# A change to a kernel

A Trainium2 kernel in raw Bass. Each change is traced through the code before it is run; then its result is given, and at the end why.

## The inputs

From the reference program:

~~~python
D_MODEL = 1024
BATCH = 1
SEQ = 256
DEPTH = 2
HEAD_DIM = 64
ROPE_DIM = HEAD_DIM // 4
ROPE_THETA = 500000.0
NORM_EPS = 1e-6
Q_BLOCK = 128
A_HEADS = D_MODEL // 128
A_WIDTH = A_HEADS * HEAD_DIM
A_PATTERNS = ((128, 1), (512, 4), (2048, 16))
B_WIDTH = D_MODEL - A_WIDTH
B_GROUP = 16
B_GROUPS = B_WIDTH // B_GROUP
B_STATE = 64
DT_MIN = 1e-3
DT_MAX = 1e-1
C_HEADS = D_MODEL // HEAD_DIM
C_NOPE = HEAD_DIM - ROPE_DIM
C_VDIM = HEAD_DIM
C_LATENT = D_MODEL // 4
IDX_HEADS = 8
IDX_DIM = 64
TOPK_MAX = 256
C_SPLITS = (C_HEADS * ROPE_DIM, C_HEADS * C_NOPE, C_LATENT, ROPE_DIM, IDX_HEADS * IDX_DIM, IDX_DIM)
C_IN = sum(C_SPLITS) + IDX_HEADS
FF_DENSE = ((8 * D_MODEL // 3 + 127) // 128) * 128
N_EXPERTS = 8
TOP_K_EXPERTS = 2
FF_EXPERT = 7 * D_MODEL // 2
kernel_name = 'hybrid_dilated_s5_dsa_moe_adaln'
~~~

The reference program's inputs, by name, type and shape:

~~~text
x: float32 [1, 256, 1024]
c: float32 [1, 1024]
w_ada: float32 [2, 1024, 6144]
b_ada: float32 [2, 6144]
g_mix: float32 [2, 1024]
g_ffn: float32 [2, 1024]
g_final: float32 [1024]
e_w_in: float32 [1, 1024, 2048]
e_w_out: float32 [1, 1024, 1024]
s5_a_re: float32 [1, 32, 64]
s5_a_im: float32 [1, 32, 64]
s5_log_dt: float32 [1, 32]
s5_b_re: float32 [1, 32, 64, 16]
s5_b_im: float32 [1, 32, 64, 16]
s5_c_re: float32 [1, 32, 16, 64]
s5_c_im: float32 [1, 32, 16, 64]
s5_d: float32 [1, 32, 16]
s5_w_glu: float32 [1, 512, 512]
s5_b_glu: float32 [1, 512]
ff_w_gate: float32 [1, 1024, 2816]
ff_w_up: float32 [1, 1024, 2816]
ff_w_down: float32 [1, 2816, 1024]
o_w_in: float32 [1, 1024, 1880]
o_w_out: float32 [1, 1024, 1024]
mla_g_kv: float32 [1, 256]
mla_w_uk: float32 [1, 256, 16, 48]
mla_w_uv: float32 [1, 256, 16, 64]
moe_w_router: float32 [1, 1024, 8]
moe_b_router: float32 [1, 8]
moe_w_gate: float32 [1, 8, 1024, 3584]
moe_w_up: float32 [1, 8, 1024, 3584]
moe_w_down: float32 [1, 8, 3584, 1024]
~~~

## The kernel

This version passes the check below. Parts that the changes do not touch are left out, as marked.

~~~python
import numpy as np
from contextlib import ExitStack
import concourse.bass as bass
from concourse import mybir
F32 = mybir.dt.float32
F32R = mybir.dt.float32r
U32 = mybir.dt.uint32
I32 = mybir.dt.int32
ALU = mybir.AluOpType
ACT = mybir.ActivationFunctionType
AX = mybir.AxisListType
P = 128
D = 1024
S = 256
NT = S // P
KD = D // P
# ... lines 17 to 35 left out
E = 8
# ... lines 37 to 40 left out
NCI = 4
# ... lines 42 to 50 left out
OVER = P
NLEV = 8
TWO_PI = (6.28125, 0.0019353071693331, 1.0253131677018246e-11)
C_ID, C_ONE, C_TRI = 0, P, 2 * P
# ... lines 55 to 61 left out
C_HM = C_SIN + NT * HALF
C_TOK = C_HM + 2
C_SEL = C_TOK + 2
NC = C_SEL + 1
# ... lines 66 to 94 left out
class Steps:
    def __init__(self, eng, sem):
        self.eng, self.sem, self.n = eng, sem, 0
# ... lines 98 to 102 left out
    def wait(self):
        if self.reg is None:
            self.eng.wait_ge(self.sem, self.n)
        else:
            self.eng.wait_ge(self.sem, self.reg * self.per + self.n)
    def enter(self, reg, first, per):
        self.reg, self.per, self.at = reg, per, self.n
        self.n -= first * per
    def leave(self, first, turns):
        assert self.n + first * self.per == self.at + self.per, (self.n, self.at, self.per)
        self.n = self.at + turns * self.per
        self.reg = None
def trunk(nc, A, out):
    ctx = ExitStack()
    with ctx:
        def sb(name, shape, dt=F32):
            return ctx.enter_context(nc.sbuf_tensor(name, shape, dt))
        def sem(name):
            return ctx.enter_context(nc.semaphore(name))
        cst = sb("cst", [P, NC])
# ... lines 123 to 127 left out
        bias_rows = sb("bias_rows", [P, P])
# ... lines 129 to 134 left out
        w_r = sb("w_r", [P, KD, E])
        b_r = sb("b_r", [P, E])
        g_kv = sb("g_kv", [P, 2])
        top_i = sb("top_i", [P, NT, E], U32)
        job_tab = sb("job_tab", [P, 3 * E], I32)
        AT_UT, AT_ADA, AT_WIDE, AT_WORK = 0, KD * S, KD * S + 6 * D, KD * S + 6 * D + 2 * SLOT
# ... lines 141 to 144 left out
        uT = at("uT", AT_UT, [P, KD, S])
# ... lines 146 to 151 left out
        ps = [ctx.enter_context(nc.psum_tensor(f"ps{i}", [P, 512], F32)) for i in range(8)]
        ident = cst[:, C_ID:C_ID + P]
        ones = cst[:, C_ONE:C_ONE + P]
        tri = cst[:, C_TRI:C_TRI + P]
        sel_col = cst[:, C_SEL:C_SEL + 1]
        def iota(n):
            return cst[:, C_IOTA:C_IOTA + n]
# ... lines 159 to 236 left out
        late_in = sem("late_in")
# ... lines 238 to 242 left out
        dve_steps, act_steps, pool_steps = sem("dve_steps"), sem("act_steps"), sem("pool_steps")
# ... lines 244 to 254 left out
        tables_ready = sem("tables_ready")
# ... lines 256 to 268 left out
        router_done = sem("router_done")
        gap_ready = sem("gap_ready")
        gap_exp = sem("gap_exp")
        member_ready = sem("member_ready")
        pos_done = sem("pos_done")
        sel_ready = sem("sel_ready")
# ... lines 275 to 281 left out
        e_ready = sem("e_ready")
# ... lines 283 to 339 left out
        mid_e = cst[:, C_CNT:C_CNT + 512]
        sel = cst[:, C_ONE:C_ONE + NT * P].rearrange("p (t s) -> p t s", t=NT)
        selT = at("selT", AT_WORK + W3.at, [P, S], F32R)
        W3.take(S)
        info = W3.take(NT, 2)
        slot_info = W3.take(2)
        cur = W3.take(NT, 2)
        lg = W3.take(NT, E)
        top = W3.take(NT, E)
        rt = bias_rows[:, 0:NT * 48].rearrange("p (t i) -> p t i", t=NT)
# ... lines 350 to 355 stand in the diff
        stream = []
        fills = [0] * NS1
        users = {"weights": 0, "ada": 0, "split": 0}
        last = [None] * NS1
# ... lines 360 to 393 left out
        def ff_pieces(kind, b, slot, n=FW):
            if kind in ("gate", "up"):
                return [(block_ap(slot, KD, n), kp(A["ff_w_" + kind][0])[:, :, bass.ds(b * FW, n)])]
            return [(block_ap(slot, n // P, D), kp(A["ff_w_down"][0, bass.ds(b * FW, n), :]))]
        FFK = ("gate", "down", "up")
        ff_slot = {k: (n_item[0] + j) % NS0 for k, j in (("gate", 0), ("up", 1), ("down", 3))}
# ... lines 400 to 402 left out
        ff_first = ff_static(("gate", "up"), 0)
# ... lines 404 to 451 left out
        moe_c0 = users["split"]
        moe_fill0 = list(fills)
        moe_items = [("gate", 0), ("up", 0)]
        for b in range(1, MB):
            moe_items += [("gate", b), ("up", b), ("down", b - 1)]
# ... lines 457 to 466 left out
        def moe_chunk(slot, c):
# ... lines 468 to 516 left out
        def _(sp):
            def load(entry):
                slot, pieces, before = entry
                if before is not None:
                    sp.wait_ge(used[before[0]], before[1])
                for dst, src in pieces:
                    sp.dma_start(dst, src).then_inc(fill[slot], 16)
            def small(name, src):
                at_, n = rows_at[name]
                sp.dma_start(vec_rows[at_:at_ + n, :], src.rearrange("o (k p) -> (o k) p", p=P)).then_inc(rows_in, 16)
# ... lines 527 to 530 left out
            sp.dma_start(bias_rows[0:BROWS, :], A["b_ada"].rearrange("l (k p) -> (l k) p", p=P)).then_inc(bias_in, 16)
            for e in static_before[:n_first]:
                load(e)
            sp.dma_start(cst[:, P:C_COS], A["consts"][:, P:C_COS]).then_inc(tables_in, 16)
            for e in static_before[n_first:]:
                load(e)
            def ff_load(k, b, n=FW):
                pieces = ff_pieces("down", b - 1, ff_slot[k]) if k == "down" else ff_pieces(k, b, ff_slot[k], n)
                for dst, src in pieces:
                    sp.dma_start(dst, src).then_inc(fill[ff_slot[k]], 16)
            for k in FFK:
                sp.wait_ge(used[ff_last1[k][0]], ff_last1[k][1])
# ... lines 543 to 545 left out
            with sp.Fori(0, FB - 3) as i:
                for k in FFK:
                    sp.wait_ge(lo_ready, i * CB + (ff_chunks1 + ff_chunk[k] + NCI))
                    ff_load(k, i + 2)
            for k in FFK:
                sp.wait_ge(lo_ready, (FB - 3) * CB + (ff_chunks1 + ff_chunk[k] + NCI))
# ... lines 552 to 554 left out
            def moe_load(m, e):
                kind, b = moe_items[m]
                s = m % NS1
                if kind == "down":
                    src = A["moe_w_down"][0, bass.ds(e, 1), b * 512:(b + 1) * 512, :]
                    sp.dma_start(block_ap(s, 4, D), src.rearrange("e (k p) n -> p (e k) n", p=P)).then_inc(fill[s], 16)
                else:
                    src = A["moe_w_" + kind][0, bass.ds(e, 1), :, b * 512:(b + 1) * 512]
                    sp.dma_start(block_ap(s, KD, 512), src.rearrange("e (k p) n -> p (e k) n", p=P)).then_inc(fill[s], 16)
# ... lines 564 to 570 stand in the diff
                sp.wait_ge(lo_ready, e * CE + (moe_c0 + NCI * (m - NS1 + 1)))
            with sp.Fori(0, E - 1) as e:
                for m in range(NS1, NI):
                    moe_wait(m, e)
# ... lines 575 to 581 left out
            sp.wait_ge(tables_ready, 1)
            with sp.If(sp.value_load(job_tab[0:1, 2 * E:2 * E + 1], min_val=0, max_val=E) > 0):
                with sp.Fori(0, E) as e:
                    n_e = sp.value_load(job_tab[0:1, bass.ds(e, 1)], min_val=0, max_val=S)
                    with sp.If(n_e > OVER):
                        job = sp.value_load(job_tab[0:1, bass.ds(e + E, 1)], min_val=E, max_val=2 * E)
# ... lines 588 to 590 left out
            for t in range(NT):
                sp.wait_ge(y_final, t + 1)
                sp.dma_start(out_tok[:, t, :], final_y[:, t, :]).then_inc(out_stored, 16)
            sp.wait_ge(out_stored, 16 * NT)
        @block.gpsimd
        def _(pool):
            step = Steps(pool, pool_steps)
            par = lambda i: s5_p[:, i, :]
            def mul(o, a, b):
                step.wait()
                return step(nc.gpsimd.tensor_tensor(o, a, b, ALU.mult))
            def add(o, a, b):
                step.wait()
                return step(nc.gpsimd.tensor_tensor(o, a, b, ALU.add))
            def sub(o, a, b):
                step.wait()
                return step(nc.gpsimd.tensor_tensor(o, a, b, ALU.subtract))
            def affine(o, a, m, b):
                step.wait()
                return step(nc.gpsimd.tensor_scalar(o, a, m, b, ALU.mult, ALU.add))
            with nc.allow_non_contiguous_dma(reason="small parameters"):
                pool.dma_start(w_r[:, :, :], A["moe_w_router"][0].rearrange("(k p) e -> p k e", p=P)).then_inc(late_in, 16)
                pool.dma_start(b_r[:, :], A["moe_b_router"].broadcast_to([P, E])).then_inc(late_in, 16)
# ... lines 614 to 624 left out
            step.wait()
            nc.gpsimd.tensor_tensor(par(DEN), par(DEN), par(T2), ALU.add).then_inc(s5_den, 1)
            pool.wait_ge(cs_ready, 1)
            def power(n):
# ... lines 629 to 633 left out
                step.wait()
                nc.gpsimd.tensor_scalar(powers[:, n + 1, 1, :], par(T2), 2.0, 0.0, ALU.mult, ALU.add).then_inc(powers_ready, 1)
# ... lines 636 to 641 left out
            for i, (x, y, op) in enumerate(((0, 1, ALU.subtract), (1, 0, ALU.add))):
                mul(s5_t, f(FI), b_in[:, y, :, :])
                mul(b_bar[:, i, :, :], f(FR), b_in[:, x, :, :])
                step.wait()
# ... lines 646 to 661 left out
            pool.dma_start(gate_row[:, 0, :], A["g_final"].unsqueeze(0).broadcast_to([P, D])).then_inc(late_in, 16)
        @block.tensor
        def _(pe):
            mm = nc.tensor.matmul
# ... lines 666 to 670 left out
            def mm3(o, xh, xl, wh, wl, start, stop):
                mm(o, xh, wh, start=start, stop=False)
# ... lines 673 to 705 left out
            def gate_of(i, part, bank):
                pe.wait_ge(part_ready, i + 1)
                mm(ps[bank][:, :], sel_col.broadcast_to([P, P]), part, start=True, stop=True).then_inc(mod_summed, 1)
# ... lines 709 to 760 left out
            mm(ps[6][:, 0:G_S5], row_one, row_dt, start=True, stop=True).then_inc(dt_ready, 1)
# ... lines 762 to 1028 left out
            def logits(pr):
# ... lines 1030 to 1033 left out
                for t in range(NT):
                    for i in range(2):
                        r = slice(HD * i, HD * i + HD)
                        w = mm(ps[2 + i][:, KOFF[t]:KOFF[t] + KEYS[t]], qiT[r, pr, t * P:(t + 1) * P], kiT[r, 0:KEYS[t]],
# ... lines 1038 to 1059 left out
            for i in range(4):
                t, half = i // 2, i % 2
                for k in range(2):
                    w = mm(ps[4 + i][:, 0:384], ckvT[:, k, t * P:(t + 1) * P], uk_ap[:, k, half * 384:(half + 1) * 384],
# ... lines 1064 to 1068 left out
            for i in range(4):
                t, half = i // 2, i % 2
                for k in range(2):
                    w = mm(ps[i][:, :], ckvT[:, k, t * P:(t + 1) * P], uv_ap[:, k, half * 512:(half + 1) * 512],
# ... lines 1073 to 1118 left out
            def o_out_part(n, t):
                ap, got = o_out[n]
                arrived(got)
                for k in range(KD):
                    w = mm(ps[4 + 2 * n + t][:, :], ctxT[:, k, t * P:(t + 1) * P], ap[:, k, :], start=k == 0, stop=k == KD - 1)
                w.then_inc(mix_out_done, 1)
# ... lines 1125 to 1131 stand in the diff
            pe.wait_ge(gate_ready, 6)
            o_out_part(0, 0)
            o_out_part(1, 0)
            o_out_part(0, 1)
# ... lines 1136 to 1153 stand in the diff
                        o = ps[6 + bank][:, k * P:(k + 1) * P]
                        d = slice((4 * bank + k) * P, (4 * bank + k + 1) * P)
# ... lines 1156 to 1161 stand in the diff
            eh = lambda k, t: e_hi[:, k, :]
            el = lambda k, t: e_lo[:, k, :]
            UF = FB * NT
            def expert(job, g, gather_next):
                def unit(b):
                    return job * MB + (UF + b)
                def chunks(kind, b):
# ... lines 1169 to 1174 stand in the diff
                    pe.wait_ge(mid_ready, unit(b) + 1)
                    for i in range(4):
                        w = tr(ps[2][:, i * P:(i + 1) * P], mid_e[:, i * P:(i + 1) * P])
                    w.then_inc(midT_done, 1)
                def down(b, cs=range(NCI)):
                    pe.wait_ge(midT_ready, unit(b) + 1)
                    for c in cs:
                        pe.wait_ge(lo_ready, chunks("down", b) + (c + 1))
                        for half in range(2):
                            n = slice(half * 512, (half + 1) * 512)
# ... lines 1185 to 1191 stand in the diff
                    if b == 0:
                        pe.wait_ge(mid_ready, unit(0))
                    if b == 1:
                        pe.wait_ge(selT_ready, job + 1)
# ... lines 1196 to 1205 left out
                    if b == 3 and gather_next:
                        pe.wait_ge(scatter_added, job * 4 + 4)
                        gather(g + 1)
# ... lines 1209 to 1211 left out
                down(MB - 1)
            def scatter(t, banks):
                for half in range(2):
                    n = slice(half * 512, (half + 1) * 512)
# ... lines 1216 to 1222 stand in the diff
            n_over = pe.value_load(job_tab[0:1, 2 * E:2 * E + 1], min_val=0, max_val=E)
            with pe.If(n_over > 0):
                with pe.Fori(0, E) as e:
                    n_e = pe.value_load(job_tab[0:1, bass.ds(e, 1)], min_val=0, max_val=S)
                    with pe.If(n_e > OVER):
                        job = pe.value_load(job_tab[0:1, bass.ds(e + E, 1)], min_val=E, max_val=2 * E)
                        pe.wait_ge(scatter_added, job * 4)
                        gather(job + 1)
                        expert(job, job + 1, False)
# ... lines 1232 to 1236 left out
        def _(act):
# ... lines 1238 to 1251 left out
            act.dma_start(cst[:, C_COS:], A["consts"][:, C_COS:]).then_inc(consts_in, 16)
# ... lines 1253 to 1270 left out
            def pads():
                act.wait_ge(s5_in, 16 * 4)
                act.wait_ge(consts_in, 16)
                for i in range(2):
                    for g in range(2):
                        fn(c_pad[:, i, :, g * P_S5:(g + 1) * P_S5], c_in[:, i, :, :], ACT.Copy,
                           scale=cst[:, C_HM + g:C_HM + g + 1]).then_inc(s5_pads, 1)
# ... lines 1278 to 1297 left out
            def rms(src, junk, width, t):
                step(fn(junk, src, ACT.Square, accum_out=stat[:, t:t + 1]))
                step.wait()
# ... lines 1301 to 1314 left out
            def norm_first_out():
                act.wait_ge(mod_ready, 1)
                for k in (0, 1, 4, 5):
                    act.wait_ge(hnT_done, k // 2 + 1)
                    fn(uT[:, k, :], ps[k // 2][:, (k % 2) * S:(k % 2 + 1) * S], ACT.Identity, scale=mod_a[:, 0, k:k + 1],
# ... lines 1320 to 1327 left out
            def norm_hi(n, t):
                norm_out(n, t, 4)
                act.wait_ge(uT_ready, KD * (2 * n + t))
                for half in range(2):
                    ks, ts = slice(4 * half, 4 * half + 4), slice(t * P, (t + 1) * P)
                    fn(x_hi[:, ks, ts], uT[:, ks, ts], ACT.Copy).then_inc(x_hi_ready, 1)
# ... lines 1334 to 1422 left out
            def item_high(q, slot, value, chunk, chunks=range(NCI)):
                arrived(slot, value)
                for c in chunks:
                    high(q + c, c, *chunk(slot, c))
# ... lines 1427 to 1450 left out
            item_high(ff_first["up"][2], *ff_first["up"][:2], ff_chunk_of(FW))
# ... lines 1452 to 1454 left out
            with act.Fori(0, FB - 2) as i:
# ... lines 1456 to 1460 left out
            item_high(ff_last["down"][2], *ff_last["down"][:2], ff_half_chunk)
            roots()
            def o_high(it, chunks=range(NCI)):
                n, (slot, value, q) = it
                item_high(q, slot, value, ff_chunk_of(n), chunks)
# ... lines 1466 to 1546 left out
                if pair:
                    head_out(n - 1, ctxT, pair - 1)
            head_out(A_HEADS + C_HEADS - 1, ctxT, C_HEADS // 2 - 1)
            roots()
            for t in range(NT):
# ... lines 1552 to 1573 stand in the diff
                              job * (16 * PER) + (moe_fill0[m % NS1] + 16 * (m // NS1 + 1)), moe_chunk, cs)
                def silu_of(b):
                    act.wait_ge(chunk_done, job * CE + (moe_c0 + NCI * (moe_at["gate", b] + 1)))
                    act.wait_ge(midT_done, job * MB + (UF + b))
                    fn(mid_e[:, :], ps[0][:, :], ACT.Silu).then_inc(silu_done, 1)
                def midT_high_of(b):
# ... lines 1580 to 1589 stand in the diff
                        convert("up", b, (2, 3))
                        y_high(job, 1)
                    else:
                        convert("up", b)
                    if b == 4 and gather_next:
                        slots_in(g + 1)
                    if b:
                        midT_high_of(b - 1)
                        convert("down", b - 1, (0, 1))
                        silu_of(b)
                        convert("down", b - 1, (2, 3))
                convert("down", MB - 1, (0,))
                midT_high_of(MB - 1)
                convert("down", MB - 1, (1,))
                if gather_next:
                    act.wait_ge(chunk_done, job * CE + (moe_c0 + NCI * (moe_at["up", MB - 1] + 1)))
                    slots_high(g + 1)
                convert("down", MB - 1, (2, 3))
            def y_high(job, half):
# ... lines 1609 to 1617 stand in the diff
            with act.If(n_over > 0):
                with act.Fori(0, E) as e:
                    n_e = act.value_load(job_tab[0:1, bass.ds(e, 1)], min_val=0, max_val=S)
                    with act.If(n_e > OVER):
                        job = act.value_load(job_tab[0:1, bass.ds(e + E, 1)], min_val=E, max_val=2 * E)
                        slots_in(job + 1)
                        slots_high(job + 1)
                        expert(job, job + 1, False)
# ... lines 1626 to 1629 left out
        def _(dve):
# ... lines 1631 to 1633 left out
            def chained(ins):
                step(ins)
                step.wait()
            V.memset(row_one, 1.0)
            V.memset(eps[:, :], EPS).then_inc(eps_ready, 1)
            def columns(i, layer, summed, bank):
# ... lines 1640 to 1642 left out
                V.scalar_tensor_tensor(mod_a[:, i, :], m[:, 1, :], 1.0, g_col[:, 2 * i + layer, :], ALU.add,
                                       ALU.mult).then_inc(mod_ready, 1)
            def low(q, c, src, n=P):
                dve.wait_ge(hi_ready, q + 1)
                f = src.free_size()
                V.tensor_tensor(w_lo[0:n, c, 0:f], src, w_hi[0:n, c, 0:f].bitcast(F32), ALU.subtract).then_inc(lo_ready, 1)
            def item_low(q, slot, chunk, chunks=range(NCI)):
                for c in chunks:
                    low(q + c, c, *chunk(slot, c))
# ... lines 1652 to 1657 left out
            def norm_first_out():
                for k in (2, 3, 6, 7):
                    dve.wait_ge(hnT_done, k // 2 + 1)
                    V.tensor_scalar(uT[:, k, :], ps[k // 2][:, (k % 2) * S:(k % 2 + 1) * S], mod_a[:, 0, k:k + 1],
                                    mod_b[:, 0, k:k + 1], ALU.mult, ALU.add).then_inc(uT_ready, 1)
            def norm_out(n, t, base=0):
                m = n % 2
                dve.wait_ge(hnT_done, 4 * n + 2 * t + 2)
                for k in range(4, KD):
                    V.tensor_scalar(uT[:, k, t * P:(t + 1) * P], ps[base + 2 * t + 1][:, (k - 4) * P:(k - 3) * P],
                                    mod_a[:, m, k:k + 1], mod_b[:, m, k:k + 1], ALU.mult, ALU.add).then_inc(uT_ready, 1)
            def norm_split(n, t):
                norm_out(n, t, 4)
                for half in range(2):
                    dve.wait_ge(x_hi_ready, 4 * (n - 1) + 2 * t + half + 1)
                    ks, ts = slice(4 * half, 4 * half + 4), slice(t * P, (t + 1) * P)
                    V.tensor_tensor(x_lo[:, ks, ts], uT[:, ks, ts], x_hi[:, ks, ts].bitcast(F32), ALU.subtract).then_inc(x_ready, 1)
            def rope(dst, src, t, n, sem_):
# ... lines 1676 to 1679 left out
                chained(V.tensor_tensor(dst[:, :, 0:HALF], a, b, ALU.subtract))
                step(V.tensor_tensor(a, x2, cos(t, n), ALU.mult))
                chained(V.tensor_tensor(b, x1, sin(t, n), ALU.mult))
                V.tensor_tensor(dst[:, :, HALF:ROPE], a, b, ALU.add).then_inc(sem_, 1)
            def heads(ap, n):
                return ap.rearrange("p (h d) -> p h d", h=n)
            def mask_max(n, neg):
# ... lines 1687 to 1690 left out
                for t in range(NT):
                    c = slice(KOFF[t], KOFF[t] + KEYS[t])
                    step(V.tensor_tensor_reduce(out=sm[:, q, c], in0=ps[n % 2][:, c], in1=neg[:, c], scale=1.0, scalar=NEG,
                                                op0=ALU.add, op1=ALU.max, accum_out=stat[:, 6 + 2 * q + t:7 + 2 * q + t]))
                step.wait()
                V.tensor_scalar(stat[:, 12 + 2 * q:14 + 2 * q], stat[:, 6 + 2 * q:8 + 2 * q], -SC, None,
                                ALU.mult).then_inc(max_ready, 1)
            def weights_sum(n, l1):
# ... lines 1699 to 1701 left out
                if not l1:
                    for t in range(NT):
                        x = sm[:, q, KOFF[t]:KOFF[t] + KEYS[t]]
                        c = cst[:, C_CNT + KOFF[t]:C_CNT + KOFF[t] + KEYS[t]]
                        step(V.tensor_tensor_reduce(out=x, in0=x, in1=c, scale=1.0, scalar=0.0, op0=ALU.mult, op1=ALU.add,
                                                    accum_out=den[:, t:t + 1]))
                    step.wait()
                V.reciprocal(rden, den).then_inc(rden_ready, 1)
            def residual(t, gates, m, banks, base=None):
                dve.wait_ge(gate_ready, gates)
                for n in range(2):
# ... lines 1713 to 1717 left out
                    V.tensor_tensor(x, x, y, ALU.add).then_inc(h_ready, 1)
# ... lines 1719 to 1722 left out
            V.tensor_scalar(par(KK), par(ANG), 1 / (2 * np.pi), ROUND, ALU.mult, ALU.add).then_inc(s5_x, 1)
# ... lines 1724 to 1736 left out
            V.tensor_scalar(powers[:, 0, 0, :], par(CS), -2.0, 1.0, ALU.mult, ALU.add).then_inc(cs_ready, 1)
# ... lines 1738 to 1789 left out
            def turn(j):
# ... lines 1791 to 1795 left out
                step.wait()
# ... lines 1797 to 1799 left out
                V.tensor_tensor(s5_v[:, 1, :], bu[:, 1, :], rotB[:, 0, :], ALU.subtract).then_inc(bu_used, 1)
                step.wait()
# ... lines 1802 to 1812 left out
            def y_before_gelu(t):
                dve.wait_ge(y_part_done, 4 * t + 4)
                V.scalar_tensor_tensor(s5_y[:, t, :], s_inT[:, t, :], s5_d[:, t:t + 1], ps[7][:, (t % 2) * S:(t % 2 + 1) * S],
                                       ALU.mult, ALU.add).then_inc(y_pre, 1)
# ... lines 1817 to 1854 left out
            def midT_low(u0, w=FW):
                for t in range(NT):
                    dve.wait_ge(midT_hi_ready, u0 + t + 1)
                    V.tensor_tensor(mT_lo[:, t, 0:w // P, :], ps[2 + t][:, 0:w].rearrange("p (i t) -> p i t", t=P),
                                    mT_hi[:, t, 0:w // P, :].bitcast(F32), ALU.subtract).then_inc(midT_ready, 1)
# ... lines 1860 to 1875 left out
            def o_low(it, chunks=range(NCI)):
                n, (slot, _, q) = it
                item_low(q, slot, ff_chunk_of(n), chunks)
            def k_index(t):
# ... lines 1880 to 1885 left out
                step.wait()
# ... lines 1887 to 1901 left out
            def add_score(i):
                dve.wait_ge(relu_ready, i + 1)
                dve.wait_ge(ki_ready, 2)
                for t in range(NT):
# ... lines 1906 to 1909 left out
                    else:
                        w = V.scalar_tensor_tensor(score[:, c], sm[:, i % 2, c], wi, score[:, c], ALU.mult, ALU.add)
# ... lines 1912 to 1950 left out
            chained(V.tensor_tensor(score, score, cst[:, C_CB:C_CB + KW], ALU.add))
            for i in range(TOPK // 8):
                for t in range(NT):
                    step(V.max(top8[:, t, :], score[:, KOFF[t]:KOFF[t] + KEYS[t]]))
                step.wait()
# ... lines 1956 to 1958 left out
                step.wait()
            chained(V.tensor_scalar(selneg, score, NEG / 3, BIG, ALU.is_le, ALU.mult))
            chained(V.tensor_tensor(selneg, selneg, cst[:, C_CAU:C_CAU + KW], ALU.mult))
            chained(V.tensor_scalar(selneg, selneg, BIG, None, ALU.subtract))
# ... lines 1963 to 1972 left out
                    columns(1, 1, 16, 7)
            for t in range(NT):
                residual(t, 6, 0, (4 + t, 6 + t), 4)
                dve.wait_ge(h_ready, 8 + 2 * t + 2)
# ... lines 1977 to 2026 stand in the diff
                for t in range(NT):
                    step(V.tensor_scalar(cur[:, t, 0:1], possel[:, t, bass.ds(e, 1)], float(-P * rnd_), None, ALU.add))
                    step(V.tensor_copy(info[:, t, 1:2], comb[:, t, bass.ds(e, 1)]))
                step.wait()
                for t in range(NT):
                    w = V.tensor_scalar(sel[:, t, :], iota(P), cur[:, t, 0:1], None, ALU.is_equal)
# ... lines 2033 to 2040 stand in the diff
            def back(g, job):
# ... lines 2042 to 2048 stand in the diff
                def mids_of(b):
                    dve.wait_ge(chunk_done, job * CE + (moe_c0 + NCI * (moe_at["up", b] + 1)))
                    dve.wait_ge(silu_done, job * MB + (UF + b + 1))
                    V.tensor_tensor(mid_e[:, :], mid_e[:, :], ps[1][:, :], ALU.mult).then_inc(mid_ready, 1)
                def midT_low_of(b):
# ... lines 2054 to 2060 stand in the diff
                convert("up", 0, (2,))
                y_low(job, 0)
                convert("up", 0, (3,))
                for b in range(1, MB):
                    convert("gate", b, (0,))
# ... lines 2066 to 2068 left out
                    convert("gate", b, (1, 2, 3))
                    convert("up", b, (0, 1))
                    if b in (1, 2):
                        scattered(job, b - 1, 0, 6)
                    convert("up", b, (2,))
                    if b in (1, 2):
                        scattered(job, b - 1, 1, 7)
                    if b == 1 and gather_next:
                        select(e_next, g + 1, 0)
                    if b == 2:
                        back(g, job)
                    convert("up", b, (3,))
                    midT_low_of(b - 1)
                    if b < MB - 1:
                        convert("down", b - 1)
                convert("down", MB - 2, (0, 1))
                mids_of(MB - 1)
                convert("down", MB - 2, (2, 3))
                convert("down", MB - 1, (0,))
                midT_low_of(MB - 1)
                convert("down", MB - 1, (1,))
                if gather_next:
                    slots_low(g + 1)
                convert("down", MB - 1, (2, 3))
            dve.wait_ge(gate_ready, 8)
            def y_out(job, half):
                dve.wait_ge(chunk_done, job * CE + moe_c0)
# ... lines 2096 to 2099 left out
            def y_low(job, half):
                dve.wait_ge(y_hi_ready, job * 2 + (half + 1))
                n = slice(half * 512, (half + 1) * 512)
                V.tensor_tensor(y_lo[:, n], y_sb[:, n], y_hi[:, n].bitcast(F32), ALU.subtract).then_inc(y_lo_ready, 1)
            def scattered(job, t, half, bank):
# ... lines 2105 to 2121 stand in the diff
                    n_e = dve.value_load(job_tab[0:1, bass.ds(e, 1)], min_val=0, max_val=S)
                    with dve.If(n_e > OVER):
                        job = dve.value_load(job_tab[0:1, bass.ds(e + E, 1)], min_val=E, max_val=2 * E)
                        step.enter(job, E, 6)
                        select(e, job + 1, 1)
                        slots_low(job + 1)
                        expert(job, None, job + 1, False)
# ... lines 2129 to 2139 left out
            dve.wait_ge(late_in, 16 * 3)
# ... lines 2141 to 2149 left out
def kernel(**inputs):
# ... lines 2151 to 2154 left out
    for name in _INS:
        a = np.ascontiguousarray(inputs[name])
        arrays[f"in_{name}"] = a
        aps[name] = nc.dram_tensor(f"in_{name}", a.shape, mybir.dt.from_np(a.dtype), kind="ExternalInput").ap()
    consts = constants()
    arrays["in_consts"] = consts
    aps["consts"] = nc.dram_tensor("in_consts", consts.shape, F32, kind="ExternalInput").ap()
    out = nc.dram_tensor("out_0", (1, S, D), F32, kind="ExternalOutput").ap()
# ... lines 2163 to 2165 left out
~~~

## The check

Each version is built for the chip and then run in the instruction-level simulator with its race detector on. The run must end, and the outputs must be finite and agree with the reference within bounds. A version can fail by a data race, a semaphore race, a deadlock, NaN or inf, wrong values, a read of memory that it has not written, or a refusal by the build. The simulator fills memory that was never written with NaN and refuses most reads of bytes that still belong to an earlier tile.

## Change 1, to the kernel above

~~~diff
--- before.py
+++ after.py
@@ -350,6 +350,8 @@
         possel = W3.take(NT, E + 1)
         comb = W3.take(NT, E + 1)
         jobs = W3.take(3 * E)
+        one_e = bias_rows[:, NT * 48:NT * 48 + E]
+        info_first = sem("info_first")
         final_y = hn
         w_ada = A["w_ada"]
         kp = lambda ap: ap.rearrange("(k p) n -> p k n", p=P)
@@ -564,7 +566,7 @@
             for m in moe_order:
                 sp.wait_ge(used[moe_last0[m][0]], moe_last0[m][1])
                 moe_load(m, 0)
-            sp.wait_ge(router_done, 1)
+            sp.wait_ge(router_done, 2)
             for m in range(NS0, NS1):
                 moe_load(m, 0)
             def moe_wait(m, e):
@@ -1125,7 +1127,7 @@
             def router(t):
                 pe.wait_ge(uT_ready, 40 + KD * (t + 1))
                 for k in range(KD):
-                    w = mm(ps[4][:, t * E:(t + 1) * E], uT[:, k, t * P:(t + 1) * P], w_r[:, k, :],
+                    w = mm(ps[4 + 2 * t][:, 0:E], uT[:, k, t * P:(t + 1) * P], w_r[:, k, :],
                            start=k == 0, stop=k == KD - 1)
                     release(w)
                 return w
@@ -1136,18 +1138,19 @@
             norm(3, 0)
             o_out_part(1, 1)
             pending[0] = 2
+            pe.wait_ge(late_in, 16 * 2)
+            router(0).then_inc(router_done, 1)
             norm(3, 1)
-            pe.wait_ge(late_in, 16 * 2)
-            router(0)
             router(1).then_inc(router_done, 1)
+            member = lambda t: rt[:, t, 16:24]
             pe.wait_ge(member_ready, 1)
-            member = lambda t: rt[:, t, 16:24]
             mm(ps[5][:, 0:E], tri, member(0), start=True, stop=True)
-            mm(ps[5][:, E:2 * E], tri, member(1), start=True, stop=False)
-            mm(ps[5][:, E:2 * E], ones, member(0), start=False, stop=True)
-            mm(ps[5][:, 2 * E:3 * E], ones, member(0), start=True, stop=False)
-            mm(ps[5][:, 2 * E:3 * E], ones, member(1), start=False, stop=True).then_inc(pos_done, 1)
-            def gather(g):
+            mm(ps[5][:, E:2 * E], ones, member(0), start=True, stop=False)
+            pe.wait_ge(member_ready, 2)
+            mm(ps[5][:, E:2 * E], tri, member(1), start=False, stop=True).then_inc(pos_done, 1)
+            mm(ps[4][:, 2 * E:3 * E], ones, member(0), start=True, stop=False)
+            mm(ps[4][:, 2 * E:3 * E], ones, member(1), start=False, stop=True).then_inc(pos_done, 1)
+            def gather(g, first=False):
                 pe.wait_ge(sel_ready, g + 1)
                 for bank in range(2):
                     for k in range(4):
@@ -1156,6 +1159,8 @@
                         for t in range(NT):
                             w = mm(o, hn[:, t, d], sel[:, t, :], start=t == 0, stop=t == NT - 1)
                     w.then_inc(gather_done, 1)
+                if first:
+                    pe.wait_ge(info_first, 1)
                 for t in range(NT):
                     w = mm(ps[3][:, 0:2], sel[:, t, :], info[:, t, :], start=t == 0, stop=t == NT - 1)
                 w.then_inc(info_done, 1)
@@ -1169,6 +1174,8 @@
                     return job * CE + (moe_c0 + NCI * moe_at[kind, b])
                 def project(kind, b, bank):
                     for c in range(NCI):
+                        if kind == "gate" and b == 0 and c % 2 == 0:
+                            pe.wait_ge(e_ready, g * 2 + (c // 2 + 1))
                         chunk_mm(chunks(kind, b) + c, c, [ps[bank][:, :]], eh, el, (2 * c, 2 * c + 1), halves(512), 512,
                                  c == 0, c == NCI - 1)
                 def transposes(b):
@@ -1185,7 +1192,6 @@
                             w = mm3(ps[4 + half][:, :], eT_hi[:, b % 2, c, :], eT_lo[:, b % 2, c, :], w_hi[:, c, n], w_lo[:, c, n],
                                     b == 0 and c == 0, b == MB - 1 and c == NCI - 1)
                         w.then_inc(chunk_done, 1)
-                pe.wait_ge(e_ready, g * 2 + 2)
                 for b in range(MB):
                     pe.wait_ge(silu_done, unit(b))
                     project("gate", b, 0)
@@ -1216,7 +1222,7 @@
                     mm(ps[banks[half]][:, :], selT[:, t * P:(t + 1) * P], y_hi[:, n], start=True, stop=False)
                     mm(ps[banks[half]][:, :], selT[:, t * P:(t + 1) * P], y_lo[:, n], start=False,
                        stop=True).then_inc(scatter_done, 1)
-            gather(0)
+            gather(0, True)
             with pe.Fori(0, E) as e:
                 expert(e, e, True)
             pe.wait_ge(tables_ready, 1)
@@ -1552,22 +1558,23 @@
                 act.wait_ge(h_ready, 8 + 2 * t + 2)
                 rms(h[:, t, :], hn[:, t, :], D, t)
                 norm_out(3, t)
+            item_high(moe_c0, 0, moe_fill0[0] + 16, moe_chunk)
             act.wait_ge(gap_ready, 1)
             fn(rt[:, :, 40:41], rt[:, :, 41:42], ACT.Exp).then_inc(gap_exp, 1)
             fn(stat[:, 30:31], eps[:, 0:1], ACT.Silu)
             UF = FB * NT
-            def slots_in(g):
-                for i in range(2):
+            def slots_in(g, halves_=(0, 1)):
+                for i in halves_:
                     act.wait_ge(gather_done, g * 2 + (i + 1))
                     for k in range(4 * i, 4 * i + 4):
                         w = fn(x_e[:, k, :], ps[6 + i][:, (k % 4) * P:(k % 4 + 1) * P], ACT.Identity, scale=mod_a[:, 1, k:k + 1],
                                bias=mod_b[:, 1, k:k + 1])
                     w.then_inc(x_e_ready, 1)
-            def slots_high(g):
-                for i in range(2):
+            def slots_high(g, halves_=(0, 1)):
+                for i in halves_:
                     act.wait_ge(x_e_ready, g * 2 + (i + 1))
                     fn(e_hi[:, 4 * i:4 * i + 4, :], x_e[:, 4 * i:4 * i + 4, :], ACT.Copy).then_inc(e_hi_ready, 1)
-            def expert(job, g, gather_next):
+            def expert(job, g, gather_next, gate_made=False):
                 def convert(kind, b, cs=range(NCI)):
                     m = moe_at[kind, b]
                     item_high(job * CE + (moe_c0 + NCI * m), m % NS1,
@@ -1580,10 +1587,11 @@
                     act.wait_ge(midT_done, job * MB + (UF + b + 1))
                     fn(eT_hi[:, b % 2, :, :], ps[2][:, :].rearrange("p (i t) -> p i t", i=4), ACT.Copy).then_inc(midT_hi_ready, 1)
                 for b in range(MB):
-                    convert("gate", b, (0,))
-                    if b == 1:
-                        silu_of(0)
-                    convert("gate", b, (1, 2, 3))
+                    if b or not gate_made:
+                        convert("gate", b, (0,))
+                        if b == 1:
+                            silu_of(0)
+                        convert("gate", b, (1, 2, 3))
                     if b == 0:
                         convert("up", b, (0, 1))
                         y_high(job, 0)
@@ -1609,9 +1617,11 @@
                 act.wait_ge(y_sb_ready, job * 2 + (half + 1))
                 n = slice(half * 512, (half + 1) * 512)
                 fn(y_hi[:, n], y_sb[:, n], ACT.Copy).then_inc(y_hi_ready, 1)
-            slots_in(0)
-            slots_high(0)
-            with act.Fori(0, E) as e:
+            for i in range(2):
+                slots_in(0, (i,))
+                slots_high(0, (i,))
+            expert(0, 0, True, True)
+            with act.Fori(1, E) as e:
                 expert(e, e, True)
             act.wait_ge(tables_ready, 1)
             n_over = act.value_load(job_tab[0:1, 2 * E:2 * E + 1], min_val=0, max_val=E)
@@ -1977,50 +1987,56 @@
                 norm_scale(3, t, 9 + t)
                 dve.wait_ge(mod_ready, 4)
                 norm_out(3, t)
-            dve.wait_ge(router_done, 1)
-            for t in range(NT):
-                step(V.tensor_tensor(lg[:, t, :], ps[4][:, t * E:(t + 1) * E], b_r[:, :], ALU.add))
             step(V.memset(possel[:, :, E:E + 1], -1.0))
             step(V.memset(comb[:, :, E:E + 1], 0.0))
-            step.wait()
-            for t in range(NT):
-                step(V.max(top[:, t, :], lg[:, t, :]))
-            step.wait()
-            for t in range(NT):
-                step(V.max_index(top_i[:, t, :], top[:, t, :], lg[:, t, :]))
-            step.wait()
-            step(V.tensor_copy(rt[:, :, 24:26], top_i[:, :, 0:2]))
-            V.tensor_tensor(rt[:, :, 41:42], top[:, :, 1:2], top[:, :, 0:1], ALU.subtract).then_inc(gap_ready, 1)
-            step.wait()
-            for t in range(NT):
+            step(V.memset(one_e, 1.0))
+            for t in range(NT):
+                step(V.tensor_copy(info[:, t, 0:1], cst[:, C_TOK + t:C_TOK + t + 1]))
+            for t in range(NT):
+                dve.wait_ge(router_done, t + 1)
+                chained(V.tensor_tensor(lg[:, t, :], ps[4 + 2 * t][:, 0:E], b_r[:, :], ALU.add))
+                chained(V.max(top[:, t, :], lg[:, t, :]))
+                chained(V.max_index(top_i[:, t, :], top[:, t, :], lg[:, t, :]))
+                chained(V.tensor_copy(rt[:, t, 24:26], top_i[:, t, 0:2]))
                 for i in range(2):
                     step(V.tensor_scalar(rt[:, t, 8 * i:8 * i + 8], iota(E), rt[:, t, 24 + i:25 + i], None, ALU.is_equal))
+                step.wait()
+                V.tensor_tensor(rt[:, t, 16:24], rt[:, t, 0:8], rt[:, t, 8:16], ALU.add).then_inc(member_ready, 1)
+            V.tensor_tensor(rt[:, :, 41:42], top[:, :, 1:2], top[:, :, 0:1], ALU.subtract).then_inc(gap_ready, 1)
+            dve.wait_ge(member_ready, 2)
+            dve.wait_ge(pos_done, 1)
+            for t in range(NT):
+                step(V.scalar_tensor_tensor(possel[:, t, 0:E], ps[5][:, t * E:(t + 1) * E], 1.0, rt[:, t, 16:24], ALU.add, ALU.mult))
             step.wait()
-            V.tensor_tensor(rt[:, :, 16:24], rt[:, :, 0:8], rt[:, :, 8:16], ALU.add).then_inc(member_ready, 1)
+            chained(V.tensor_scalar(possel[:, :, 0:E], possel[:, :, 0:E], -1.0, None, ALU.add))
+            dve.wait_ge(pos_done, 2)
+            for t in range(NT):
+                w = V.tensor_scalar(sel[:, t, :], iota(P), possel[:, t, 0:1], None, ALU.is_equal)
+                if t == 0:
+                    step(w)
+            w.then_inc(sel_ready, 1)
+            cnt, rnd, over = jobs[:, 0:E], jobs[:, E:2 * E], jobs[:, 2 * E:3 * E]
+            chained(V.tensor_copy(cnt, ps[4][:, 2 * E:3 * E]))
             dve.wait_ge(gap_exp, 1)
             chained(V.tensor_scalar(rt[:, :, 42:43], rt[:, :, 40:41], 1.0, None, ALU.add))
             chained(V.reciprocal(rt[:, :, 43:44], rt[:, :, 42:43]))
             chained(V.tensor_tensor(rt[:, :, 44:45], rt[:, :, 40:41], rt[:, :, 43:44], ALU.mult))
             for t in range(NT):
-                chained(V.tensor_scalar(comb[:, t, 0:E], rt[:, t, 0:8], rt[:, t, 43:44], None, ALU.mult))
-                chained(V.scalar_tensor_tensor(comb[:, t, 0:E], rt[:, t, 8:16], rt[:, t, 44:45], comb[:, t, 0:E], ALU.mult, ALU.add))
-            dve.wait_ge(pos_done, 1)
-            dve.wait_ge(member_ready, 1)
-            for t in range(NT):
-                chained(V.scalar_tensor_tensor(possel[:, t, 0:E], ps[5][:, t * E:(t + 1) * E], 1.0, rt[:, t, 16:24], ALU.add, ALU.mult))
-            chained(V.tensor_scalar(possel[:, :, 0:E], possel[:, :, 0:E], -1.0, None, ALU.add))
-            cnt, rnd, over = jobs[:, 0:E], jobs[:, E:2 * E], jobs[:, 2 * E:3 * E]
-            chained(V.tensor_copy(cnt, ps[5][:, 2 * E:3 * E]))
-            chained(V.tensor_scalar(over, cnt, OVER + 0.5, None, ALU.is_gt))
-            chained(V.tensor_tensor_scan(rnd, ones[:, 0:E], over, 0.0, ALU.mult, ALU.add))
-            step(V.tensor_copy(job_tab[:, 0:E], cnt))
-            step(V.tensor_copy(job_tab[:, 2 * E:2 * E + 1], rnd[:, E - 1:E]))
+                step(V.tensor_scalar(comb[:, t, 0:E], rt[:, t, 0:8], rt[:, t, 43:44], None, ALU.mult))
             step.wait()
-            chained(V.tensor_tensor(rnd, rnd, over, ALU.subtract))
-            chained(V.tensor_scalar(rnd, rnd, float(E), None, ALU.add))
-            V.tensor_copy(job_tab[:, E:2 * E], rnd).then_inc(tables_ready, 1)
-            for t in range(NT):
-                step(V.tensor_copy(info[:, t, 0:1], cst[:, C_TOK + t:C_TOK + t + 1]))
+            for t in range(NT):
+                step(V.scalar_tensor_tensor(comb[:, t, 0:E], rt[:, t, 8:16], rt[:, t, 44:45], comb[:, t, 0:E], ALU.mult, ALU.add))
+            step.wait()
+            V.tensor_copy(info[:, :, 1:2], comb[:, :, 0:1]).then_inc(info_first, 1)
+            def job_tables():
+                chained(V.tensor_scalar(over, cnt, OVER + 0.5, None, ALU.is_gt))
+                chained(V.tensor_tensor_scan(rnd, one_e, over, 0.0, ALU.mult, ALU.add))
+                step(V.tensor_copy(job_tab[:, 0:E], cnt))
+                step(V.tensor_copy(job_tab[:, 2 * E:2 * E + 1], rnd[:, E - 1:E]))
+                step.wait()
+                chained(V.tensor_tensor(rnd, rnd, over, ALU.subtract))
+                chained(V.tensor_scalar(rnd, rnd, float(E), None, ALU.add))
+                V.tensor_copy(job_tab[:, E:2 * E], rnd).then_inc(tables_ready, 1)
             UF = FB * NT
             def select(e, g, rnd_):
                 step.wait()
@@ -2033,8 +2049,8 @@
                     if t == 0:
                         step(w)
                 w.then_inc(sel_ready, 1)
-            def slots_low(g):
-                for i in range(2):
+            def slots_low(g, halves_=(0, 1)):
+                for i in halves_:
                     dve.wait_ge(e_hi_ready, g * 2 + (i + 1))
                     k = slice(4 * i, 4 * i + 4)
                     V.tensor_tensor(e_lo[:, k, :], x_e[:, k, :], e_hi[:, k, :].bitcast(F32), ALU.subtract).then_inc(e_ready, 1)
@@ -2042,7 +2058,7 @@
                 dve.wait_ge(info_done, g + 1)
                 chained(V.tensor_copy(slot_info, ps[3][:, 0:2]))
                 V.tensor_scalar(selT[:, :], iota(S), slot_info[:, 0:1], None, ALU.is_equal).then_inc(selT_ready, 1)
-            def expert(job, e_next, g, gather_next):
+            def expert(job, e_next, g, gather_next, gate_made=False):
                 def convert(kind, b, cs=range(NCI)):
                     m = moe_at[kind, b]
                     item_low(job * CE + (moe_c0 + NCI * m), m % NS1, moe_chunk, cs)
@@ -2054,7 +2070,8 @@
                     dve.wait_ge(midT_hi_ready, job * MB + (UF + b + 1))
                     V.tensor_tensor(eT_lo[:, b % 2, :, :], ps[2][:, :].rearrange("p (i t) -> p i t", i=4),
                                     eT_hi[:, b % 2, :, :].bitcast(F32), ALU.subtract).then_inc(midT_ready, 1)
-                convert("gate", 0)
+                if not gate_made:
+                    convert("gate", 0)
                 y_out(job, 0)
                 convert("up", 0, (0, 1))
                 y_out(job, 1)
@@ -2105,17 +2122,23 @@
                 dve.wait_ge(scatter_done, job * 4 + (2 * t + half + 1))
                 y = h[:, t, half * 512:(half + 1) * 512]
                 V.tensor_tensor(y, y, ps[bank][:, :], ALU.add).then_inc(scatter_added, 1)
+            gate_low = lambda *cs: item_low(moe_c0, 0, moe_chunk, cs)
+            gate_low(0, 1)
+            slots_low(0, (0,))
+            gate_low(2)
+            slots_low(0, (1,))
+            gate_low(3)
             step(V.memset(ps[4][:, :], 0.0))
             step(V.memset(ps[5][:, :], 0.0))
             step(V.memset(slot_info, 0.0))
             step.wait()
             V.tensor_scalar(selT[:, :], iota(S), slot_info[:, 0:1], None, ALU.is_equal).then_inc(selT_ready, 1)
-            select(0, 0, 0)
-            slots_low(0)
-            with dve.Fori(0, E) as e:
-                step.enter(e, 0, 6)
+            expert(0, 1, 0, True, True)
+            job_tables()
+            with dve.Fori(1, E) as e:
+                step.enter(e, 1, 6)
                 expert(e, e + 1, e, True)
-            step.leave(0, E)
+            step.leave(1, E - 1)
             n_over = dve.value_load(job_tab[0:1, 2 * E:2 * E + 1], min_val=0, max_val=E)
             with dve.If(n_over > 0):
                 with dve.Fori(0, E) as e:
~~~

### Trace

1. The hunks, in order:
 - Setup: `one_e` is `bias_rows` columns 96..103; new semaphore `info_first`.
 - SP: `router_done` wait goes 1 to 2.
 - PE: the router writes `ps[4 + 2*t][:, 0:E]`. `router(0)` moves before `norm(3, 1)`, each call increments `router_done`, and position matmuls split between `ps[5]` and `ps[4]`. `gather(0, True)` waits on `info_first`, and the `e_ready` wait moves into `project`.
 - ACT: gate 0 is converted early, slots 0 go by halves, `expert(0,…)` is peeled, and the loop starts at 1.
 - DVE: per-tile routing, `sel` written inline, `job_tables()` deferred past expert 0, gate 0 lows interleaved with `slots_low`, `step.enter(e, 1, 6)`.

2. Names and space. `rt` is `bias_rows[:, 0:96]`, and `one_e` is columns 96..103 of 128. `V.memset(one_e, 1.0)` writes it before `tensor_tensor_scan` reads it. The bias DMA filled the same buffer long before, as it did for `rt`. SBUF does not grow. Is `ones` still intact for that scan? No: `sel` covers `C_ONE` up to `C_ONE + 256`, so both `ones` and `tri` are overwritten. The scan now reads `one_e`, which closes that.

3. Do the router banks collide? `o_out_part(n, t)` writes `ps[4 + 2n + t]`, and DVE `residual(0)` reads banks 4 and 6. `norm_out(3, t)` uses base 0, so banks 0..3. `router(0)` waits for `uT_ready` 40+8=48; DVE's share of that follows `residual(0)`. It writes bank 4. `router(1)` waits for 56 and writes bank 6, also read only by `residual(0)`. `residual(1)` reads 5 and 7. No overlap while PE writes.

4. Could 48 be met by tile 1 increments? Tile 1's norm needs `norm(3, 1)`, now issued after `router(0)`, so the first 48 can only be tile 0's. Does `router(0)` wait on anything behind it? `norm_out(3, 0)` on ACT and DVE needs only `norm(3, 0)`, which is earlier. No cycle.

5. `router_done`. `router(0)` gives 1 and `router(1)` gives 2. DVE waits `t + 1`, and SP waits 2 before the loads that formerly waited for the end of both. Each matches. `pending[0] = 2` is set before both orders, and the first `release(w)` calls still come from router matmuls, before the `k == 7` matmul that carries `router_done`.

6. `late_in` 32 moves one norm earlier. Its first two increments are `w_r` and `b_r`; the third DMA, into `gate_row[:, 0, :]`, stands after left-out pool lines, so its gate is not visible. If it hung on `router_done` 1, the changed meaning would matter; no printed line says so.

7. Position matmuls. `member_ready` 1 permits `member(0)`; DVE meanwhile writes tile 1 columns of `rt`, which are other bytes. In bank 5, `0:E` is a finished group before `E:2E` starts. The Trainium skill says on PSUM that `first_mm` clears bits and not data, so the finished columns survive. `E:2E` gets ones·m0, then tri·m1 without start: the same sum. `pos_done` is 1 there. Counts go to bank 4 columns 16..23, whose tile 0 logits DVE read before `member_ready` 1. `pos_done` becomes 2. DVE reads bank 5 at 1 while PE writes bank 4, a different bank.

8. Does writing `sel` clobber `tri` under PE? `dve.wait_ge(pos_done, 2)` stands before it, and the skill's TensorE page has matmuls completing in program order, so all reads have ended. `sel` uses `possel[:, t, 0:1]`, equal to round 0 of `select(0,0,0)` with offset zero. `sel_ready` becomes 1 once, as `gather(0)` expects.

9. `info`. Column 0 is copied from `C_TOK` early with `step`, and several step waits follow. Column 1 comes from `comb[:, :, 0:1]` after `step.wait()` and raises `info_first`. PE waits for 1 before the `ps[3]` matmul; banks 6 and 7 need no `info`. `comb` needs `gap_exp`, from ACT after `item_high`. Can that stall forever? `item_high` needs slot 0's load; SP issues its `moe_order` loads before waiting on `router_done`, gated only by `used` counts from earlier users and router releases. The previous chunks belong to earlier PE work. No ring appears.

10. Early writes into W3 tiles (`possel`, `comb`, `info`) now precede the router wait. DVE has by then waited on `hnT_done` of `norm(3, 1)`, issued after `o_out_part(1, 1)` on PE, so earlier readers there have ended. `uT`, still being read by the router, is a separate range at `AT_UT`.

11. Gate 0. ACT's call passes q=`moe_c0`, slot 0, value `moe_fill0[0] + 16`, exactly `convert("gate", 0)` for job 0. DVE order is chunks 0,1; half 0; chunk 2; half 1; chunk 3. PE waits `e_ready` 1 at c=0 and 2 at c=2. Chunk c uses k=2c,2c+1, so c=0,1 need k 0..3 and c=2,3 need 4..7. For g=7 the waits are 15 and 16. ACT supplies `e_hi_ready` 1 and 2 after the gather halves. `if b or not gate_made` still runs `silu_of(0)` at b=1.

12. Banks 4 and 5 are zeroed after `cnt` and `possel` were read by chained instructions; PE then works in 6, 7, 3 and 0. `y_out` comes after `step.wait()`.

13. Step arithmetic. `enter(e, 1, 6)` lowers n by 6; at e=1 waits give 6 + at − 6 = at. One traced body adds 6 (select 5, back 1), so the assertion is at + 6 = at + 6. `leave(1, 7)` gives at + 42. Middle trip e=4: at + 18, three turns done. Correct. `tables_ready` rises after expert 0; PE, ACT and SP wait for it only after their expert loops or loads. `jobs` is the last W3 take printed, so its longer life meets no printed alias.

14. Is `sel` for g=1 written over a live read by `gather(0)`, whose info matmul is now later? `select` sits at b=1, ahead of `back`. DVE passes `convert("gate", 1)` chunks first; ACT's high for those reuses `w_hi`, so it follows PE's gate 0 or up 0 matmuls, behind the info matmul in order. The exact guard inside `high` is left out, but nothing in its order changed.

15. Forecast: no printed line breaks. The riskiest new access is the inline `sel` write over `ones` and `tri`, closed by `dve.wait_ge(pos_done, 2)`. The residual doubt is the unseen pool gate for the third `late_in` DMA. A pass is expected.

Verdict before the run: it passes the check (chance of passing: 78 in 100).

### Result

The version passed the check. It also gave the right result on a Trainium2 chip.

## Why change 1 passed

A near version failed with a data race:

~~~text
PsumBankConflict: PSUM bank conflict (core 0): DVE READ(ps5) and the earlier PE WRITE(ps5) both use PSUM bank 5, partitions 0-31, and nothing orders them: the earlier instruction is PE instruction #2129 and engine DVE is only synchronized with PE instructions through #2127.
Prior Instruction I-2991 :  PE Matmult out=[dt.float32@ps5_set+16:[[512, 128], [1, 8]]] in=[dt.float32@bias_rows_set+64:[[128, 128], [1, 8]], dt.float32@cst_set+128:[[2213, 128], [1, 128]]] start_tensor_calc=False stop_tensor_calc=True tile_size=(128, 128) tile_position=(0, 0)  update:S[pos_done]++1
[cut]
~~~

From that version to this one:

~~~diff
--- before.py
+++ after.py
@@ -1149,6 +1149,6 @@
             pe.wait_ge(member_ready, 2)
             mm(ps[5][:, E:2 * E], tri, member(1), start=False, stop=True).then_inc(pos_done, 1)
-            mm(ps[5][:, 2 * E:3 * E], ones, member(0), start=True, stop=False)
-            mm(ps[5][:, 2 * E:3 * E], ones, member(1), start=False, stop=True).then_inc(pos_done, 1)
+            mm(ps[4][:, 2 * E:3 * E], ones, member(0), start=True, stop=False)
+            mm(ps[4][:, 2 * E:3 * E], ones, member(1), start=False, stop=True).then_inc(pos_done, 1)
             def gather(g, first=False):
                 pe.wait_ge(sel_ready, g + 1)
@@ -2017,5 +2017,5 @@
             w.then_inc(sel_ready, 1)
             cnt, rnd, over = jobs[:, 0:E], jobs[:, E:2 * E], jobs[:, 2 * E:3 * E]
-            chained(V.tensor_copy(cnt, ps[5][:, 2 * E:3 * E]))
+            chained(V.tensor_copy(cnt, ps[4][:, 2 * E:3 * E]))
             dve.wait_ge(gap_exp, 1)
             chained(V.tensor_scalar(rt[:, :, 42:43], rt[:, :, 40:41], 1.0, None, ALU.add))
~~~

The easiest place to break is the early DVE read of bank 5. DVE waits only for `dve.wait_ge(pos_done, 1)` and then reads `ps[5][:, t * E:(t + 1) * E]`, while PE goes straight on to the two count matmuls.

In the near version those matmuls wrote `ps[5][:, 2 * E:3 * E]`. The message prints the second one: output `ps5_set+16`, eight columns, input `bias_rows_set+64` (member(1), since 48 + 16 = 64) and `cst_set+128` (`ones`), with `update:S[pos_done]++1`. That is PE #2129, while DVE is synchronized only through #2127, likely the `tri, member(1)` matmul carrying the first increment. The columns are disjoint (0..15 against 16..23), yet the bank is shared. The rule comes from the message, and the Trainium skill's PSUM page agrees: guard by bank × quadrant, not by address.

Here the counts go to `ps[4][:, 2 * E:3 * E]`, so DVE reads bank 5 while PE writes bank 4. Bank 4 is itself ordered. DVE's tile 0 logits read is chained before the `member_ready` increments that PE awaits, and `tensor_copy(cnt, ps[4][:, 2 * E:3 * E])` stands after `dve.wait_ge(pos_done, 2)`. The near version on a chip: not run.

The trace in hindsight. The forecast was right. Step 7 decided it: "DVE reads bank 5 at 1 while PE writes bank 4, a different bank". Step 15 instead ranked the `sel` write as riskiest; the near run shows the bank split was the place that breaks.
Step 3 is false in "also read only by `residual(0)`": `ps[6]` is also read by DVE for tile 1 logits, by ACT in `slots_in` and by DVE in `scattered`.
Step 12 is false in "`possel` were read by chained instructions": the two bank 5 reads use `step(...)` followed by one `step.wait()`.
Steps 6, 9 and 14 rested partly on left-out lines (the third `late_in` gate, `moe_order`, the guard in `high`). The pass shows that none failed in the check's run.

To carry over. When one PE semaphore wait is split so that DVE may read PSUM earlier, check that the PE matmuls issued after the first increment write another bank or quadrant, or are ordered after DVE's read, and that the new bank's earlier readers are ordered too; disjoint columns are not enough.
